# Final layer norm of the token rows: first tile's scale and shift moved to GpSimd, VectorE centring released by the matmul semaphore, output stores reordered

A Trainium2 kernel in raw Bass, reviewed for correctness before it was run.

## The reference

~~~python
import jax
import jax.numpy as jnp
from jax import lax
import numpy as np
D_MODEL = 1024
BATCH = 1
SEQ = 256
DEPTH = 2
DEC_BATCH = 1
DEC_SEQ = 64
PAST_LEN = 256
CHUNK = 64
D_MIX = D_MODEL
CONV_DIM = D_MIX // 2
CONV_W = 3
GLA_HEADS = 4
GLA_DV = D_MIX - CONV_DIM
GLA_HEAD_V = GLA_DV // GLA_HEADS
GLA_HEAD_K = GLA_HEAD_V // 2
GLA_QK = GLA_HEADS * GLA_HEAD_K
GATE_RANK = 16
GATE_TEMP = 16.0
D_FF = 3584
N_EXPERTS = 8
TOP_K = 2
N_DENSE = (DEPTH + 1) // 2
N_MOE = DEPTH // 2
ALPHA = (2 * DEPTH) ** 0.25
BETA = (8 * DEPTH) ** -0.25
LN_EPS = 1e-5
IN_COLS = 3 * CONV_DIM + 2 * GLA_QK + 2 * GLA_DV + GATE_RANK
IN_SPLITS = (CONV_DIM, 2 * CONV_DIM, 3 * CONV_DIM, 3 * CONV_DIM + GLA_QK, 3 * CONV_DIM + 2 * GLA_QK,
             3 * CONV_DIM + 2 * GLA_QK + GLA_DV, 3 * CONV_DIM + 2 * GLA_QK + 2 * GLA_DV)
kernel_name = "hymba_conv_gla_deepnorm_stream_step"
def _layer_norm(x, g, b):
    xf = x.astype(jnp.float32)
    mu = jnp.mean(xf, axis=-1, keepdims=True)
    var = jnp.mean(jnp.square(xf - mu), axis=-1, keepdims=True)
    y = (xf - mu) * lax.rsqrt(var + LN_EPS) * g.astype(jnp.float32) + b.astype(jnp.float32)
    return y.astype(x.dtype)
def _short_conv(u, buf, w):
    T = u.shape[1]
    u_ext = jnp.concatenate([buf.astype(u.dtype), u], axis=1)
    out = u_ext[:, 0:T] * w[0]
    for i in range(1, CONV_W):
        out = out + u_ext[:, i:i + T] * w[i]
    return out, u_ext[:, T:]
def _gla_chunked(q, k, v, log_a, s0):
    B, T, H, DK = q.shape
    DV = v.shape[-1]
    L = min(CHUNK, T)
    NC = T // L
    f32 = jnp.float32
    q = q.astype(f32).reshape(B, NC, L, H, DK)
    k = k.astype(f32).reshape(B, NC, L, H, DK)
    v = v.astype(f32).reshape(B, NC, L, H, DV)
    b = jnp.cumsum(log_a.astype(f32).reshape(B, NC, L, H, DK), axis=2)
    b_last = b[:, :, -1:]
    qg = q * jnp.exp(b)
    kg = k * jnp.exp(-b)
    kd = k * jnp.exp(b_last - b)
    causal = jnp.tril(jnp.ones((L, L), dtype=bool))
    scores = jnp.einsum('bnihk,bnjhk->bnhij', qg, kg)
    scores = jnp.where(causal, scores, 0.0)
    o_intra = jnp.einsum('bnhij,bnjhv->bnihv', scores, v)
    d_state = jnp.einsum('bnjhk,bnjhv->bnhkv', kd, v)
    decay = jnp.exp(b_last[:, :, 0])
    def step(s, inp):
        dec, ds = inp
        return dec[..., None] * s + ds, s
    s_final, s_prev = lax.scan(step, s0.astype(f32),
                               (jnp.moveaxis(decay, 1, 0), jnp.moveaxis(d_state, 1, 0)))
    s_prev = jnp.moveaxis(s_prev, 0, 1)
    o_inter = jnp.einsum('bnihk,bnhkv->bnihv', qg, s_prev)
    o = (o_intra + o_inter).reshape(B, T, H, DV)
    return o, s_final
def _mixer(x, conv_buf, gla_s, w_in, w_alpha2, b_alpha, conv_w, gla_norm_g, w_out):
    B, T, _ = x.shape
    proj = x @ w_in
    cb, cc, ch, q, k, v, g, a_lr = jnp.split(proj, IN_SPLITS, axis=-1)
    conv_out, new_buf = _short_conv(cc * ch, conv_buf, conv_w)
    y_conv = cb * conv_out
    log_a = jax.nn.log_sigmoid((a_lr @ w_alpha2 + b_alpha).astype(jnp.float32)) / GATE_TEMP
    qh = q.reshape(B, T, GLA_HEADS, GLA_HEAD_K) * (GLA_HEAD_K ** -0.5)
    kh = k.reshape(B, T, GLA_HEADS, GLA_HEAD_K)
    vh = v.reshape(B, T, GLA_HEADS, GLA_HEAD_V)
    ah = log_a.reshape(B, T, GLA_HEADS, GLA_HEAD_K)
    o, new_s = _gla_chunked(qh, kh, vh, ah, gla_s)
    o = o * lax.rsqrt(jnp.mean(jnp.square(o), axis=-1, keepdims=True) + LN_EPS) * gla_norm_g.astype(jnp.float32)
    y_gla = o.reshape(B, T, GLA_DV).astype(x.dtype) * jax.nn.silu(g)
    out = jnp.concatenate([y_conv, y_gla], axis=-1) @ w_out
    return out, new_buf, new_s
def _swiglu(x, w_gate, w_up, w_down):
    return (jax.nn.silu(x @ w_gate) * (x @ w_up)) @ w_down
def _moe(x, router, w_gate, w_up, w_down):
    B, T, D = x.shape
    xf = x.reshape(B * T, D)
    logits = (xf @ router).astype(jnp.float32)
    top_v, top_i = lax.top_k(logits, TOP_K)
    gates = jax.nn.softmax(top_v, axis=-1)
    combine = jnp.sum(jax.nn.one_hot(top_i, N_EXPERTS, dtype=jnp.float32) * gates[..., None], axis=1)
    combine = combine.astype(x.dtype)
    y = jnp.zeros_like(xf)
    for e in range(N_EXPERTS):
        y = y + combine[:, e:e + 1] * _swiglu(xf, w_gate[e], w_up[e], w_down[e])
    return y.reshape(B, T, D)
def _trunk(x, conv_bufs, gla_states, ln_mix_g, ln_mix_b, w_in, w_alpha2, b_alpha, conv_w, gla_norm_g,
           w_out, ln_ffn_g, ln_ffn_b, ffn_w_gate, ffn_w_up, ffn_w_down, moe_router, moe_w_gate,
           moe_w_up, moe_w_down):
    new_states = []
    new_bufs = []
    for l in range(DEPTH):
        m, nb, ns = _mixer(x, conv_bufs[l], gla_states[l], w_in[l], w_alpha2[l], b_alpha[l], conv_w[l],
                           gla_norm_g[l], w_out[l])
        x = _layer_norm(ALPHA * x + m, ln_mix_g[l], ln_mix_b[l])
        if l % 2 == 0:
            f = _swiglu(x, ffn_w_gate[l // 2], ffn_w_up[l // 2], ffn_w_down[l // 2])
        else:
            f = _moe(x, moe_router[l // 2], moe_w_gate[l // 2], moe_w_up[l // 2], moe_w_down[l // 2])
        x = _layer_norm(ALPHA * x + f, ln_ffn_g[l], ln_ffn_b[l])
        new_states.append(ns)
        new_bufs.append(nb)
    return x, jnp.stack(new_states), jnp.stack(new_bufs)
def setup_inputs(seed: int = 0) -> dict:
    key = jax.random.key(seed)
    ks = jax.random.split(key, 24)
    f32 = jnp.float32
    def nrm(k, shape, scale):
        return jax.random.normal(k, shape, f32) * scale
    return {
        "x_prompt": nrm(ks[0], (BATCH, SEQ, D_MODEL), 1.0),
        "x_sample": nrm(ks[1], (DEC_BATCH, DEC_SEQ, D_MODEL), 1.0),
        "cache_conv": nrm(ks[2], (DEPTH, DEC_BATCH, CONV_W - 1, CONV_DIM), 1.0),
        "state_gla": nrm(ks[3], (DEPTH, DEC_BATCH, GLA_HEADS, GLA_HEAD_K, GLA_HEAD_V), 0.5),
        "ln_mix_g": 1.0 + nrm(ks[4], (DEPTH, D_MODEL), 0.02),
        "ln_mix_b": nrm(ks[5], (DEPTH, D_MODEL), 0.02),
        "w_in": nrm(ks[6], (DEPTH, D_MODEL, IN_COLS), D_MODEL ** -0.5),
        "w_alpha2": nrm(ks[7], (DEPTH, GATE_RANK, GLA_QK), GATE_RANK ** -0.5),
        "b_alpha": nrm(ks[8], (DEPTH, GLA_QK), 0.1),
        "conv_w": nrm(ks[9], (DEPTH, CONV_W, CONV_DIM), CONV_W ** -0.5),
        "gla_norm_g": 1.0 + nrm(ks[10], (DEPTH, GLA_HEAD_V), 0.02),
        "w_out": nrm(ks[11], (DEPTH, D_MIX, D_MODEL), BETA * D_MIX ** -0.5),
        "ln_ffn_g": 1.0 + nrm(ks[12], (DEPTH, D_MODEL), 0.02),
        "ln_ffn_b": nrm(ks[13], (DEPTH, D_MODEL), 0.02),
        "ffn_w_gate": nrm(ks[14], (N_DENSE, D_MODEL, D_FF), D_MODEL ** -0.5),
        "ffn_w_up": nrm(ks[15], (N_DENSE, D_MODEL, D_FF), D_MODEL ** -0.5),
        "ffn_w_down": nrm(ks[16], (N_DENSE, D_FF, D_MODEL), BETA * D_FF ** -0.5),
        "moe_router": nrm(ks[17], (N_MOE, D_MODEL, N_EXPERTS), D_MODEL ** -0.5),
        "moe_w_gate": nrm(ks[18], (N_MOE, N_EXPERTS, D_MODEL, D_FF), D_MODEL ** -0.5),
        "moe_w_up": nrm(ks[19], (N_MOE, N_EXPERTS, D_MODEL, D_FF), D_MODEL ** -0.5),
        "moe_w_down": nrm(ks[20], (N_MOE, N_EXPERTS, D_FF, D_MODEL), BETA * D_FF ** -0.5),
    }
def reference(x_prompt, x_sample, cache_conv, state_gla, ln_mix_g, ln_mix_b, w_in, w_alpha2, b_alpha,
              conv_w, gla_norm_g, w_out, ln_ffn_g, ln_ffn_b, ffn_w_gate, ffn_w_up, ffn_w_down,
              moe_router, moe_w_gate, moe_w_up, moe_w_down):
    weights = (ln_mix_g, ln_mix_b, w_in, w_alpha2, b_alpha, conv_w, gla_norm_g, w_out, ln_ffn_g,
               ln_ffn_b, ffn_w_gate, ffn_w_up, ffn_w_down, moe_router, moe_w_gate, moe_w_up, moe_w_down)
    n_prompt = x_prompt.shape[0]
    conv0 = jnp.zeros((DEPTH, n_prompt, CONV_W - 1, CONV_DIM), x_prompt.dtype)
    gla0 = jnp.zeros((DEPTH, n_prompt, GLA_HEADS, GLA_HEAD_K, GLA_HEAD_V), jnp.float32)
    y_prompt, state_gla_prompt, cache_conv_prompt = _trunk(x_prompt, conv0, gla0, *weights)
    y_sample, state_gla_sample, cache_conv_sample = _trunk(x_sample, cache_conv, state_gla, *weights)
    return (y_prompt, y_sample, state_gla_prompt, cache_conv_prompt, state_gla_sample, cache_conv_sample)
_drawn_inputs = setup_inputs
def setup_inputs(seed=0):
    import zlib
    import numpy as np
    out = dict(_drawn_inputs(seed))
    spreads = {}
    factors = {'gla_norm_g': 6.596}
    for name, (base, spread) in spreads.items():
        noise = np.random.default_rng([zlib.crc32(name.encode()), seed]).standard_normal(out[name].shape)
        drawn = base * np.exp(spread * noise) if base else spread * noise
        out[name] = jnp.asarray(drawn.astype(out[name].dtype))
    for name, factor in factors.items():
        out[name] = (out[name] * factor).astype(out[name].dtype)
    return out
~~~

## The kernel before

This version passed the check below.

Parts that the change does not touch are left out, as marked.

~~~python
from contextlib import ExitStack
import concourse.bass as bass
from concourse import mybir
F32 = mybir.dt.float32
F32R = mybir.dt.float32r
I32 = mybir.dt.int32
ALU = mybir.AluOpType
ACT = mybir.ActivationFunctionType
AXX = mybir.AxisListType.X
P = 128
UNIT = 2048
RAW = 6
SPLIT = 3
AHEAD = SPLIT - 1
LN_EPS = 1e-5
LOG_EXP = "natural_log_exp_and_others"
def hybrid_stream_step(nc, x_prompt, x_sample, cache_conv, state_gla, ln_mix_g, ln_mix_b, w_in, w_alpha2,
                       b_alpha, conv_w, gla_norm_g, w_out, ln_ffn_g, ln_ffn_b, ffn_w_gate, ffn_w_up,
                       ffn_w_down, moe_router, moe_w_gate, moe_w_up, moe_w_down,
                       y_prompt, y_sample, state_prompt, cache_prompt, state_sample, cache_sample):
    DEPTH, D, IN_COLS = w_in.shape
    SEQ, DEC = x_prompt.shape[1], x_sample.shape[1]
    T = SEQ + DEC
    _, _, HEADS, DK, DV = state_gla.shape
    CONV_W, CONV = conv_w.shape[1:]
    RANK = w_alpha2.shape[1]
    F = ffn_w_gate.shape[2]
    E = moe_router.shape[2]
    ALPHA = (2 * DEPTH) ** 0.25
    GATE_TEMP = 16.0
    CHUNK = 64
    KT = D // P
    TT = -(-T // P)
    TOK = [min(P, T - P * t) for t in range(TT)]
    NCH = T // CHUNK
    LAST = SEQ // CHUNK
    PAIRS = HEADS * DK // P
    VT = HEADS * DV // P
    CT = CONV // P
    FC = F // 512
    assert DEPTH == 2 and D == 1024 and T == 320 and DEC == CHUNK and SEQ % CHUNK == 0
    assert DV == P and DK == 64 and HEADS == 4 and CONV == 512 and F % 512 == 0 and CONV_W == 3
    CB, CC, CH = 0, CONV, 2 * CONV
    Q = 3 * CONV
    K = Q + HEADS * DK
    V = K + HEADS * DK
    G = V + HEADS * DV
    AL = G + HEADS * DV
    IN_UNITS = [Q, K, V, V + 256, G, G + 256, CC, CH, CC + 256, CH + 256, CB, CB + 256]
    TQ, TK, TV, TG = 0, 2, 4, 8
    TCC, TCH, TCB = (12, 16), (14, 18), (20, 22)
    assert (TQ, TV, TG, TCC[0], TCH[0]) == (0, CT, 2 * CT, 3 * CT, 3 * CT + 2)
    U_IN = [0, 58]
    U_OUT = [12, 70]
    U_FFN = 16
    U_MOE = 74
    PER_CHUNK = 6
    assert PER_CHUNK % RAW == 0 and PER_CHUNK % SPLIT == 0
    assert U_IN[1] == U_FFN + PER_CHUNK * FC
    MORE = 4
    BASE = E // 2 - 1
    STATIC = 2 * BASE
    SLOTS = STATIC + MORE + 2
    ROOM = SLOTS - STATIC
    SRC = 2 * E + 2
    PC = 2 * FC
# ... lines 67 to 83 left out
    PAIR, FINAL = pair_steps(False), pair_steps(True)
    UNITS = [s for s in PAIR if s[0] in ("gate", "up", "down")]
    assert UNITS == [s for s in FINAL if s[0] in ("gate", "up", "down")]
    PER_PAIR = len(UNITS)
    PER_JOBS = len(PAIR) - PER_PAIR
    LAST_JOBS = len(FINAL) - PER_PAIR
    assert PER_PAIR % RAW == 0 and PER_PAIR % SPLIT == 0 and PER_JOBS % 2 == 0
    ctx = ExitStack()
    with ctx:
        def sb(name, shape, dt=F32):
            return ctx.enter_context(nc.sbuf_tensor(name, shape, dt))
        def sem(name):
            return ctx.enter_context(nc.semaphore(name))
# ... lines 97 to 110 left out
        N_PRM = 4 * DEPTH * KT + DEPTH * PAIRS + DEPTH * CONV_W * CT + DEPTH + DEPTH * (CONV_W - 1) * CT
        prm = sb("prm", [P, N_PRM])
        LRC = 2 * RANK
# ... lines 114 to 131 left out
        def sbe(name, shape, dt=F32):
            return early.enter_context(nc.sbuf_tensor(name, shape, dt))
# ... lines 134 to 136 left out
        def sbm(name, shape, dt=F32):
            return mix.enter_context(nc.sbuf_tensor(name, shape, dt))
# ... lines 139 to 152 left out
        CVW = T + CONV_W - 1
# ... lines 154 to 157 left out
        S_NEW = LAST + 1
# ... lines 159 to 163 left out
        y_split = over_proj.enter_context(nc.sbuf_tensor("y_split", [P, 16, T], F32R))
        over_proj.close()
        dense = ExitStack()
        def sbd(name, shape, dt=F32):
            return dense.enter_context(nc.sbuf_tensor(name, shape, dt))
# ... lines 169 to 176 left out
        def sbl(name, shape, dt=F32):
            return late.enter_context(nc.sbuf_tensor(name, shape, dt))
        def sbx(stack, name, shape, dt=F32):
            return stack.enter_context(nc.sbuf_tensor(name, shape, dt))
# ... lines 181 to 191 left out
        acc_s.close()
        y_out = sbl("y_out", [P, TT, D])
        pair_s = ExitStack()
        xg = sbx(pair_s, "xg", [P, KT, 2, 2 * P], F32R)
# ... lines 196 to 237 left out
        ctl = sbl("ctl", [1, 16], I32)
        rs_tok = sbl("rs_tok", [P, TT])
        acc_sum = sbl("acc_sum", [P, TT])
        ys_sums = sbl("ys_sums", [P, 4])
# ... lines 242 to 245 left out
        pick_g = x[:, :, :].rearrange("p k t -> p (k t)")[:, 2 * D:2 * D + TT * P].rearrange("p (t s) -> p t s", t=TT)
        gb_rows = x[:, :, :].rearrange("p k t -> p (k t)")[:, 0:2 * D].rearrange("p (a d) -> p a d", a=2)
        y_park = nc.dram_tensor("y_park", [SLOTS * P, D], F32).ap()
        ps = [ctx.enter_context(nc.psum_tensor(f"ps{b}", [P, 512], F32)) for b in range(8)]
        raw_landed = [sem(f"raw_landed{r}") for r in range(RAW)]
        hi_ready, lo_ready, unit_used = sem("hi_ready"), sem("lo_ready"), sem("unit_used")
        prm_landed, small_landed, state_landed, half_landed = (sem(n) for n in (
            "prm_landed", "small_landed", "state_landed", "half_landed"))
        x_landed = [sem(f"x_landed{t}") for t in range(TT)]
        const_step, const_ready = sem("const_step"), sem("const_ready")
        lr_split = sem("lr_split")
        prm_turned, prm_ready, x_turned = sem("prm_turned"), sem("prm_ready"), sem("x_turned")
        x_ready, xh_ready, xl_ready = sem("x_ready"), sem("xh_ready"), sem("xl_ready")
        tile_done = sem("tile_done")
        summed, sq_summed, squared, mean_done, msq_done, mean_sq, var_step, ln_var, rstd_ready, centered, scaled = (
            sem(n) for n in ("summed", "sq_summed", "squared", "mean_done", "msq_done", "mean_sq", "var_step", "ln_var",
                             "rstd_ready", "centered", "scaled"))
        by_layer = lambda name: [sem(f"{name}{l}") for l in range(DEPTH)]
        proj_ready, lr_done, lr_ready, z_done, gate_act, gate_dve = (by_layer(n) for n in (
            "proj_ready", "lr_done", "lr_ready", "z_done", "gate_act", "gate_dve"))
        kd_turned, v_turned, kd_read, v_read, score_done, score_read = (by_layer(n) for n in (
            "kd_turned", "v_turned", "kd_read", "v_read", "score_done", "score_read"))
        ds_done, st_step, o_done, o_read, o_sq, ms_done, ms_act, og_step = (by_layer(n) for n in (
            "ds_done", "st_step", "o_done", "o_read", "o_sq", "ms_done", "ms_act", "og_step"))
        silu_done, cv_step, y_conv, rows_ready, rows_turned, rowsT_ready, yh_ready, yl_ready, r_ready = (
            by_layer(n) for n in ("silu_done", "cv_step", "y_conv", "rows_ready", "rows_turned", "rowsT_ready",
                                  "yh_ready", "yl_ready", "r_ready"))
        d_silu, d_hid, d_hh, d_hl, d_added = (sem(n) for n in ("d_silu", "d_hid", "d_hh", "d_hl", "d_added"))
        lg_done, xt_done, xth_ready, xtl_ready, rt_step, rt_exp, pos_done, ctl_ready = (sem(n) for n in (
            "lg_done", "xt_done", "xth_ready", "xtl_ready", "rt_step", "rt_exp", "pos_done",
            "ctl_ready"))
        pick_ready, xg_hi_ready, gb_landed = sem("pick_ready"), sem("xg_hi_ready"), sem("gb_landed")
        job_done, job_read, m_silu, m_hid, hT_hi_ready = (sem(n) for n in (
            "job_done", "job_read", "m_silu", "m_hid", "hT_hi_ready"))
        ys_ready, ys_done, ys_hi_ready, ys_lo_ready = (sem(n) for n in (
            "ys_ready", "ys_done", "ys_hi_ready", "ys_lo_ready"))
        y_parked, last_parked, rows_known, acc_ready, combined, acc_hi_ready, acc_lo_ready = (sem(n) for n in (
            "y_parked", "last_parked", "rows_known", "acc_ready", "combined", "acc_hi_ready",
            "acc_lo_ready"))
        y_fetched = [[sem(f"y_fetched{m}_{t}") for t in range(TT)] for m in range(2)]
        gT_hi_ready = sem("gT_hi_ready")
        r_tok, sum_ready, mean_tok, mean_ready, sq_tok, ln_tok, rs_ready, z_ready = (sem(n) for n in (
            "r_tok", "sum_ready", "mean_tok", "mean_ready", "sq_tok", "ln_tok", "rs_ready", "z_ready"))
        y_ready, y_stored, stored = sem("y_ready"), sem("y_stored"), sem("stored")
        def slot(t, n, ring, a):
            return t[:, (n % ring) * UNIT:(n % ring + 1) * UNIT].rearrange("p (a c) -> p a c", a=a)
        def flat(t, n, ring):
            return t[:, (n % ring) * UNIT:(n % ring + 1) * UNIT]
        def part(t, n, ring, h):
            return flat(t, n, ring)[:, UNIT // 2 * h:UNIT // 2 * h + UNIT // 2]
        def upto(n, i, per):
            return n if i is None else i * per + n
        ST_STEPS = 1 + PAIRS * (NCH - 1)
        LAYER_STORES = 2 + 2 * PAIRS
        GD_Q, GD_KD = 7, 8
        TD_IN, TD_OUT = [0, 68], [12, 80]
        TD_FFN, TD_CHUNK = 16, 7
        UNITS_OUT = 4
        BUSY = {"x lands": 5, "x tile": 2, "first unit": 5, "norm": 19, "last chunk": 8, "first gather": 14}
        RT_LOGITS, RT_SEL, RT_DIFF = 4, 14, 19
        XT_ORDER = [1, 2, 3, 4, 5, 0]
        SMALL_LOADS = 4
        GATHERS = KT // 2
        OUT_BANKS = [(0, 1), (2, 3), (6, 7)]
        N_AT = 4
        Y_ORDER = [4, 5, 6, 7, 0, 1, 2, 3]
        HEAD = 3
        X_EARLY = 6
        X_BANK = [4, 5, 6, 7, 2, 3, 4, 5]
# ... lines 315 to 324 left out
        def _(sp):
            def load(n, src, a, i=None, per=0):
                if n >= RAW:
                    sp.wait_ge(lo_ready, upto(2 * (n - RAW + 1), i, 2 * per))
                sp.dma_start(slot(raw, n, RAW, a), src).then_inc(raw_landed[n % RAW], 16)
            def layer_units(l, between, loaded=0):
                for j, col in enumerate(IN_UNITS):
# ... lines 332 to 338 left out
            def parameters():
                row = 0
                for v, rows_of in ((ln_mix_g, "l (k p) -> (l k) p"), (ln_mix_b, "l (k p) -> (l k) p"),
# ... lines 342 to 344 left out
                    src = v if v is gla_norm_g else v.rearrange(rows_of, p=P)
                    sp.dma_start(prow[row:row + src.shape[0], :], src).then_inc(prm_landed, 16)
                    row += src.shape[0]
                sp.dma_start(w_lr[:], w_in[:, :, AL:AL + RANK].rearrange("l (k p) r -> p l k r", p=P)
                              ).then_inc(small_landed, 16)
                for part in range(2):
                    sp.dma_start(w_a2[RANK * part:RANK * part + RANK, :, :], w_alpha2.rearrange("l r c -> r l c")
                                 ).then_inc(small_landed, 16)
                sp.dma_start(w_rt[:], moe_router[0].rearrange("(k p) e -> p k e", p=P)).then_inc(small_landed, 16)
            def given_states():
                for l in range(DEPTH):
                    for h in range(PAIRS):
                        sp.dma_start(given[:, l, h, :], state_gla[l, 0, 2 * h:2 * h + 2].rearrange(
                            "a k v -> (a k) v")).then_inc(state_landed, 16)
            for t in range(TT):
                src = x_prompt[0, P * t:P * t + P, :] if t < TT - 1 else x_sample[0]
                sp.dma_start(x_in[0:TOK[t], t, :], src).then_inc(x_landed[t], 16)
            for h, landed in enumerate((half_landed, raw_landed[0])):
                k = slice(KT // 2 * h, KT // 2 * h + KT // 2)
                src = w_in[0, P * k.start:P * k.stop, IN_UNITS[0]:IN_UNITS[0] + 256]
                sp.dma_start(slot(raw, 0, RAW, KT)[:, k, :], src.rearrange("(k p) c -> p k c", p=P)).then_inc(landed, 16)
            layer_units(0, {2: parameters, RAW: given_states}, 1)
            with sp.Fori(0, FC) as c:
                for j in range(4):
                    w = (ffn_w_gate, ffn_w_up)[j % 2]
                    col = sp.snap(c * 512 + (j // 2) * 256)
                    load(U_FFN + j, w[0, :, bass.ds(col, 256)].rearrange("(k p) c -> p k c", p=P), KT, c, PER_CHUNK)
                for j in range(2):
                    row = sp.snap(c * 512)
                    load(U_FFN + 4 + j, ffn_w_down[0, bass.ds(row, 512), 512 * j:512 * j + 512].rearrange(
                        "(k p) c -> p k c", p=P), 4, c, PER_CHUNK)
            layer_units(1, {})
            def pair_units(i, experts):
                for j, (part, c, half) in enumerate(UNITS):
                    e, c = experts[c // FC], c % FC
                    if part == "down":
                        src = moe_w_down[0, bass.ds(e, 1), 512 * c + 256 * half:512 * c + 256 * half + 256, :].rearrange(
                            "e (k p) d -> p (e k) d", p=P)
                        load(U_MOE + j, src, 2, i, PER_PAIR)
                    else:
                        w = moe_w_gate if part == "gate" else moe_w_up
                        src = w[0, bass.ds(e, 1), 512 * half:512 * half + 512, 512 * c:512 * c + 512].rearrange(
                            "e (k p) d -> p (e k) d", p=P)
                        load(U_MOE + j, src, 4, i, PER_PAIR)
            with sp.Fori(0, BASE) as i:
                pair_units(i, (sp.snap(i * 2), sp.snap(i * 2 + 1)))
            sp.wait_ge(xt_done, 2 * TT)
            for a, v in enumerate((ln_ffn_g, ln_ffn_b)):
                sp.dma_start(gb_rows[:, a, :], v[DEPTH - 1:DEPTH, :].to_broadcast([P, D])).then_inc(gb_landed, 16)
            sp.wait_ge(ctl_ready, 1)
            pairs = sp.value_load(ctl[0:1, N_AT:N_AT + 1], min_val=BASE, max_val=BASE + MORE // 2)
            with sp.If(pairs > BASE):
                with sp.Fori(BASE, pairs) as i:
                    e = [sp.value_load(ctl[0:1, bass.ds(i * 2 - (STATIC - a), 1)], min_val=0, max_val=E - 1)
                         for a in range(2)]
                    pair_units(i, e)
            pair_units(pairs, (E - 2, E - 1))
            for t in range(TT):
                for half in range(2):
                    cols = slice(D // 2 * half, D // 2 * half + D // 2)
                    sp.wait_ge(y_ready, 2 * t + half + 1)
                    dst = y_prompt[0, P * t:P * t + P, cols] if t < TT - 1 else y_sample[0, :, cols]
                    sp.dma_start(dst, y_out[0:TOK[t], t, cols]).then_inc(y_stored, 16)
            sp.wait_ge(y_stored, 16 * 2 * TT)
        @block.gpsimd
        def _(pool):
            done = 0
            def const(ins):
                nonlocal done
                done += 1
                ins.then_inc(const_step, 1)
                pool.wait_ge(const_step, done)
            const(pool.memset(ident[:], 0.0))
            const(pool.affine_select(out=ident[:], in_=ident[:], compare_op=ALU.not_equal, fill=1.0, base=0,
                                     pattern=[[-1, P]], channel_multiplier=1))
            const(pool.memset(mean_d[:], 1.0 / D))
            const(pool.memset(mean_v[:], 1.0 / DV))
            const(pool.memset(ones[:], 1.0))
            const(pool.memset(cst[:, 0:1], LN_EPS))
            const(pool.memset(cst[:, 1:2], 1.0))
            const(pool.memset(keep[:], 1.0))
            const(pool.memset(keep[:].rearrange("p (c t) -> p c t", t=CHUNK)[:, :, 0:1], 0.0))
            const(pool.affine_select(out=before[:], in_=ones[:], compare_op=ALU.is_gt, fill=0.0, base=0,
                                     pattern=[[1, P]], channel_multiplier=-1))
            const(pool.memset(lower_e[:], 1.0))
# ... lines 430 to 451 left out
            def store(dst, src):
                pool.dma_start(dst, src).then_inc(stored, 16)
            for l in range(DEPTH):
                pool.wait_ge(rowsT_ready[l], 1)
# ... lines 456 to 469 left out
            pool.wait_ge(ctl_ready, 1)
            pairs = pool.value_load(ctl[0:1, N_AT:N_AT + 1], min_val=BASE, max_val=BASE + MORE // 2)
            def park(i, a, parked):
                pool.wait_ge(ys_ready, upto(2 * a + 3, i, 4))
                row = pool.snap(i * (2 * P) + a * P)
                pool.dma_start(y_park[bass.ds(row, P), :], ys[:]).then_inc(parked, 16)
            def fetch(m, y):
                for t in range(TT):
                    n = TOK[t]
                    pool.indirect_dma_start(out=y[0:n, t, :], out_offset=None, in_=y_park[:, :],
                                            in_offset=bass.IndirectOffsetOnAxis(ap=row_i[0:n, m, t:t + 1], axis=0)
                                            ).then_inc(y_fetched[m][t], 16)
            with pool.Fori(0, pairs) as i:
                park(i, 0, y_parked)
                park(i, 1, y_parked)
                pool.wait_ge(y_parked, upto(48, i, 32))
            pool.wait_ge(rows_known, 1)
            fetch(0, y_1)
            park(pairs, 0, last_parked)
            pool.wait_ge(last_parked, 16)
            fetch(1, y_2)
            for t in range(TT):
                pool.wait_ge(y_fetched[1][t], 16)
            pool.wait_ge(stored, 16 * LAYER_STORES * DEPTH)
        @block.tensor
        def _(pe):
            def split_product(out, pairs, start, stop):
                for j, (wh, wl, hi, lo) in enumerate(pairs):
                    pe.matmul(out, wh, hi, start=start and j == 0, stop=False)
                    pe.matmul(out, wh, lo, start=False, stop=False)
                    mm = pe.matmul(out, wl, hi, start=False, stop=stop and j == len(pairs) - 1)
                return mm
            def two_tiles(n, wait_input, order=range(KT), hi=None, lo=None):
                for j, k in enumerate(order):
                    wait_input(j)
                    for half in range(2):
                        cols = slice(P * half, P * half + P)
                        pair = (slot(whi, n, SPLIT, KT)[:, k, cols], slot(wlo, n, SPLIT, KT)[:, k, cols],
                                hi(k) if hi else x_hi(k), lo(k) if lo else x_lo(k))
                        mm = split_product(ps[half][:, 0:T], [pair], j == 0, j == KT - 1)
                        if j == KT - 1:
                            mm.then_inc(unit_used, 2) if half else mm.then_inc(tile_done, 1)
            def x_hi(k):
                return xh[:, k, :]
            def x_lo(k):
                return xl[:, k, :]
            def by_tile(n, a, half, hi=x_hi, lo=x_lo):
                cols = slice(P * half, P * half + P)
                return [(slot(whi, n, SPLIT, a)[:, k, cols], slot(wlo, n, SPLIT, a)[:, k, cols],
                         hi(k), lo(k)) for k in range(KT)]
            def keep_busy(n, bank=ps[7]):
# ... lines 521 to 564 left out
            def mixer(l):
# ... lines 566 to 585 left out
                def scores():
# ... lines 587 to 591 left out
                    for par in range(2):
                        r = slice(DK * par, DK * par + DK)
                        for n, (t, h) in enumerate((t, h) for t in range(2) for h in range(par, HEADS, 2)):
                            mm = pe.matmul(ps[4 + par][:, P * n:P * n + P], kg[r, h // 2, P * t:P * t + P],
                                           proj[r, TQ + h // 2, P * t:P * t + P], start=True, stop=True)
                        mm.then_inc(score_done[l], 1)
                def chunk_state(c, bank, at):
                    r = slice(CHUNK * (c % 2), CHUNK * (c % 2) + CHUNK)
                    for h in range(HEADS):
                        o = slice(DK * (h % 2), DK * (h % 2) + DK)
                        col = at + DV * (h // 2)
                        mm = pe.matmul(bank[o, col:col + DV], kd_t[r, c // 2, DK * h:DK * h + DK],
                                       v_tok[r, c // 2, DV * h:DV * h + DV], start=True, stop=True)
                    return mm
                def states():
                    for par in range(2):
                        pe.wait_ge(score_read[l], par + 1)
                        r = slice(DK * par, DK * par + DK)
                        for n, h in enumerate(range(par, HEADS, 2)):
                            mm = pe.matmul(ps[4 + par][0:DEC, CHUNK * n:CHUNK * n + CHUNK], kg[r, h // 2, 2 * P:T],
# ... lines 612 to 620 left out
                def outputs():
# ... lines 622 to 627 left out
                    for c in range(1, NCH):
                        cols = slice(CHUNK * c, CHUNK * c + CHUNK)
                        for h in range(HEADS):
                            r = slice(DK * (h % 2), DK * (h % 2) + DK)
                            s = given[r, l, h // 2, :] if c == LAST else state[r, h // 2, c, :]
                            mm = pe.matmul(ps[4 + h][:, cols], s, proj[r, TQ + h // 2, cols],
                                           start=False, stop=c == NCH - 1)
                            if c == NCH - 1:
# ... lines 636 to 834 left out
            HALVES = [slice(512 * d, 512 * d + 512) for d in range(2)]
# ... lines 836 to 853 left out
            def combine():
                def newest(d, t):
                    out, tokens = ps[OUT_BANKS[t][d]][:], slice(P * t, P * t + P)
                    pe.matmul(out, gT_hi[:, tokens], ys_hi[:, HALVES[d]], start=False, stop=False)
                    pe.matmul(out, gT_lo[:, tokens], ys_hi[:, HALVES[d]], start=False, stop=False)
                    pe.matmul(out, gT_hi[:, tokens], ys_lo[:, HALVES[d]], start=False, stop=True).then_inc(r_tok, 1)
                pe.wait_ge(ys_lo_ready, 1)
                for t in range(TT):
# ... lines 862 to 885 left out
        def _(act):
            def round_unit(n, i=None, per=0):
                act.wait_ge(raw_landed[n % RAW], upto(16 * (n // RAW + 1), i, 16 * (per // RAW)))
                if n < U_MOE:
# ... lines 890 to 935 left out
            def mixer(l):
# ... lines 937 to 1014 left out
                if l:
                    act.wait_ge(stored, 16 * LAYER_STORES * l)
                act.activation(rowsT[:], ps[6][0:2 * (CONV_W - 1) * CT, 0:P], ACT.Copy).then_inc(rowsT_ready[l], 1)
                norm(2 * l, o_mix_b, l == 0)
# ... lines 1019 to 1115 left out
            def final_norm():
                act.wait_ge(mean_ready, 1)
                for t in range(TT):
                    n = TOK[t]
                    for d in range(2):
                        act.wait_ge(r_tok, TT * d + t + 1)
                        act.activation(hm[0:n, d, :], ps[OUT_BANKS[t][d]][0:n, :], ACT.Square,
                                       bias=neg_mean[0:n, t:t + 1], accum_out=sq_sums[0:n, t, d:d + 1]).then_inc(sq_tok, 1)
                    act.wait_ge(sq_tok, 3 * t + 2)
                    act.activation(eps_1[0:n, t:t + 1], sq_sums[0:n, t, 1:2], ACT.Identity, bias=cst[0:n, 0:1],
                                   scale=1.0 / D).then_inc(sq_tok, 1)
                    act.wait_ge(sq_tok, 3 * t + 3)
                    act.activation(rs_tok[0:n, t:t + 1], sq_sums[0:n, t, 0:1], ACT.Ln, bias=eps_1[0:n, t:t + 1],
                                   scale=1.0 / D).then_inc(ln_tok, 1)
                    act.wait_ge(ln_tok, t + 1)
                    act.activation(rs_tok[0:n, t:t + 1], rs_tok[0:n, t:t + 1], ACT.Exp, scale=-0.5
                                   ).then_inc(rs_ready, 1)
            mixer(0)
            dense_mixer()
# ... lines 1135 to 1145 left out
        def _(dve):
            def rest_unit(n, i=None, per=0):
                if n < U_MOE:
                    dve.wait_ge(hi_ready, upto(2 * (n + 1), i, 2 * per))
# ... lines 1150 to 1201 left out
            def norm(stage, o_g, o_b, split):
# ... lines 1203 to 1206 left out
                dve.wait_ge(var_step, 2 * stage + 1)
                dve.tensor_scalar(sq[:, 2, :], sq[:, 2, :], 0.0, None, ALU.max).then_inc(var_step, 1)
                def center(k):
                    dve.tensor_tensor(x[:, k, :], x[:, k, :], ps[4][:, 0:T], ALU.subtract).then_inc(centered, 1)
# ... lines 1211 to 1231 left out
            def mixer(l):
# ... lines 1233 to 1273 left out
                def state_chain():
# ... lines 1275 to 1281 left out
                    if l:
                        dve.wait_ge(stored, 16 * LAYER_STORES * l)
                    dve.wait_ge(ds_done[l], 2)
                    dve.tensor_copy(state[:, :, 1, :], ps[6][:, 0:256].rearrange("p (h v) -> p h v", h=PAIRS)
# ... lines 1286 to 1453 left out
            def router():
                n = 0
                def xt_rest(first, end):
                    for m in range(first, end):
# ... lines 1458 to 1461 left out
                        dve.tensor_tensor(xt_lo[0:TOK[t], t, cols], ps[2 + j][0:TOK[t], :],
                                          xt_hi[0:TOK[t], t, cols].bitcast(F32), ALU.subtract).then_inc(xtl_ready, 1)
                def read_gather(g):
                    dve.wait_ge(xg_hi_ready, g + 1)
                    lo_of_pair(g, ps[6 + g % 2])
                def step(ins):
# ... lines 1468 to 1471 left out
                    return n
                dve.wait_ge(stored, 16 * LAYER_STORES * DEPTH)
                step(dve.memset(lg[:], 0.0))
                rest_unit(U_MOE + AHEAD)
# ... lines 1476 to 1513 left out
            def tables(c, step):
# ... lines 1515 to 1531 left out
                elif c == 1:
# ... lines 1533 to 1535 left out
                    for j in range(2):
                        step(dve.tensor_scalar(src_on[:, E * j:E * j + E], over_n[:, 0:E], float(P * (j + 1)), None,
                                               ALU.is_gt))
                    step(dve.tensor_tensor_scan(over_n[:], ones[:, 0:2 * E], src_on[:, 0:2 * E], 0.0, ALU.mult, ALU.add))
                elif c == 2:
                    step(dve.tensor_scalar(src_at[:, 0:2 * E], over_n[:], -1.0, None, ALU.add))
                    step(dve.tensor_scalar(over_k[:, 0:1], total, 0.0, None, ALU.is_gt))
                    step(dve.scalar_tensor_tensor(out=over_k[:, 0:1], in0=total, scalar=2.0, in1=over_k[:, 0:1],
                                                  op0=ALU.is_gt, op1=ALU.add))
                    step(dve.tensor_scalar(src_at[:, 2 * E:2 * E + 1], over_k[:, 0:1], 2.0, None, ALU.mult))
                    step(dve.tensor_scalar(src_at[:, 2 * E + 1:SRC], over_k[:, 0:1], 2.0, 1.0, ALU.mult, ALU.add))
                elif c == 3:
# ... lines 1548 to 1550 left out
                elif c == 4:
                    step(dve.tensor_tensor(wide4[:, 0], slot_of[:], exp_no[:].unsqueeze(1).to_broadcast(shape), ALU.mult))
                    step(dve.tensor_reduce(ctl_f[:, 0:MORE], wide4[:, 0, 0:MORE], AXX, ALU.add))
                    step(dve.tensor_scalar(ctl_f[:, N_AT:N_AT + 1], over_k[:, 0:1], float(BASE), None, ALU.add))
                    dve.tensor_copy(ctl[0:1, 0:N_AT + 1], ctl_f[0:1, 0:N_AT + 1]).then_inc(ctl_ready, 1)
                elif c == 5:
                    for j in range(2):
                        step(dve.tensor_scalar(qsh[:, :, E * j:E * j + E], qpos[:], float(-P * (j + 1)), None, ALU.add))
                        step(dve.tensor_copy(csh[:, :, E * j:E * j + E], comb[:]))
                    step(dve.tensor_copy(qsh[:, :, 2 * E:SRC], qpos[:, :, STATIC:E]))
# ... lines 1561 to 1568 left out
            def make_pick(i):
                at = slice(2 * i, 2 * i + 2) if isinstance(i, int) else bass.ds(i * 2, 2)
                full = [P, TT, 2, P]
                dve.tensor_tensor(pick[:], slot_no[:].unsqueeze(1).unsqueeze(1).to_broadcast(full),
                                  q_tab[:, :, at].unsqueeze(3).to_broadcast(full), ALU.is_equal).then_inc(pick_ready, 1)
            def rows_of_tokens(c, step):
# ... lines 1575 to 1577 left out
                if c == 0:
                    step(dve.tensor_scalar(over_k[:, 1:2], over_k[:, 0:1], float(2 * P), float(2 * P * BASE), ALU.mult,
                                           ALU.add))
                    step(dve.tensor_scalar(row_in[:], q_tab[:], 1.0, None, ALU.is_ge))
                    step(dve.scalar_tensor_tensor(out=row_in[:], in0=q_tab[:], scalar=float(P), in1=row_in[:],
                                                  op0=ALU.is_le, op1=ALU.mult))
# ... lines 1584 to 1595 left out
                elif c == 2:
                    step(dve.tensor_reduce(gate_2, row_in[:], AXX, ALU.add))
                    step(dve.tensor_reduce(gate_1, g_tab[:], AXX, ALU.add))
                    step(dve.tensor_tensor(gate_1, gate_1, gate_2, ALU.subtract))
                    step(dve.tensor_scalar(in_6[:], qpos[:, :, E - 2], 1.0, None, ALU.is_ge))
                    step(dve.scalar_tensor_tensor(out=in_6[:], in0=qpos[:, :, E - 2], scalar=float(P), in1=in_6[:],
                                                  op0=ALU.is_le, op1=ALU.mult))
# ... lines 1603 to 1615 left out
            def combine(m, y, t):
# ... lines 1617 to 1620 left out
                dve.scalar_tensor_tensor(out=acc[0:n, t, :], in0=y[0:n, t, :], scalar=gate_at[0:n, m, t:t + 1],
                                         in1=acc[0:n, t, :], op0=ALU.mult, op1=ALU.add,
                                         accum_out=acc_sum[0:n, t:t + 1] if m else None).then_inc(combined, 1)
            def pair(i, steps, step, first=False):
                last = steps is FINAL
# ... lines 1626 to 1663 left out
                        dve.tensor_tensor(gT_lo[:, 0:T], bank[:, 0:T], gT_hi[:, 0:T].bitcast(F32), ALU.subtract
                                          ).then_inc(job_read, 1)
                    else:
                        dve.wait_ge(xg_hi_ready, upto(GATHERS + c + 1, i, GATHERS))
                        lo_of_pair(c, bank)
            def final_norm():
                halves = [slice(512 * d, 512 * d + 512) for d in range(2)]
                for d, cols in enumerate(halves):
                    dve.wait_ge(ys_hi_ready, d + 1)
                    dve.scalar_tensor_tensor(out=ys_lo[:, cols], in0=ps[4 + d][:], scalar=1.0,
                                             in1=ys_hi[:, cols].bitcast(F32), op0=ALU.mult, op1=ALU.subtract,
                                             accum_out=ys_sums[:, 2 + d:3 + d]).then_inc(ys_lo_ready, 1)
                dve.wait_ge(ys_lo_ready, 2)
                dve.tensor_reduce(ys_sum[:], ys_sums[:], AXX, ALU.add).then_inc(sum_ready, 1)
                dve.tensor_scalar(acc_sum[:], acc_sum[:], -1.0 / D, None, ALU.mult).then_inc(sum_ready, 1)
                dve.wait_ge(sum_ready, 2)
                dve.wait_ge(mean_tok, 1)
                dve.scalar_tensor_tensor(out=neg_mean[:], in0=ps[4][:, 0:TT], scalar=-1.0 / D, in1=acc_sum[:],
                                         op0=ALU.mult, op1=ALU.add).then_inc(mean_ready, 1)
                dve.wait_ge(mean_ready, 1)
                dve.wait_ge(gb_landed, 32)
                def centered_rows(t):
                    n = TOK[t]
                    for d, cols in enumerate(halves):
                        dve.wait_ge(sq_tok, 3 * t + d + 1)
                        dve.scalar_tensor_tensor(out=y_out[0:n, t, cols], in0=ps[OUT_BANKS[t][d]][0:n, :],
                                                 scalar=neg_mean[0:n, t:t + 1], in1=gb_rows[0:n, 0, cols], op0=ALU.add,
                                                 op1=ALU.mult).then_inc(z_ready, 1)
                def finished(t):
                    n = TOK[t]
                    dve.wait_ge(rs_ready, t + 1)
                    dve.wait_ge(z_ready, 2 * t + 2)
                    for d, cols in enumerate(halves):
                        dve.scalar_tensor_tensor(out=y_out[0:n, t, cols], in0=y_out[0:n, t, cols],
                                                 scalar=rs_tok[0:n, t:t + 1], in1=gb_rows[0:n, 1, cols], op0=ALU.mult,
                                                 op1=ALU.add).then_inc(y_ready, 1)
                centered_rows(0)
                for t in range(TT):
                    if t + 1 < TT:
                        centered_rows(t + 1)
                    finished(t)
            mixer(0)
            dense_mixer()
            mixer(1)
            step = router()
            pair(0, PAIR, step, first=True)
            dve.wait_ge(ctl_ready, 1)
            pairs = dve.value_load(ctl[0:1, N_AT:N_AT + 1], min_val=BASE, max_val=BASE + MORE // 2)
            pair(1, PAIR, step)
            with dve.Fori(2, pairs) as i:
                pair(i, PAIR, step)
            pair(pairs, FINAL, step)
            final_norm()
_INS = ["x_prompt", "x_sample", "cache_conv", "state_gla", "ln_mix_g", "ln_mix_b", "w_in", "w_alpha2", "b_alpha",
        "conv_w", "gla_norm_g", "w_out", "ln_ffn_g", "ln_ffn_b", "ffn_w_gate", "ffn_w_up", "ffn_w_down",
        "moe_router", "moe_w_gate", "moe_w_up", "moe_w_down"]
def kernel(**inputs):
    import numpy as np
    import concourse.bacc as bacc
    from concourse.bass_utils import run_bass_kernel_spmd
    nc = bacc.Bacc("TRN2", target_bir_lowering=False, num_devices=1)
    arrays, args = {}, []
    for name in _INS:
        a = np.ascontiguousarray(inputs[name])
        arrays[f"in_{name}"] = a
        args.append(nc.dram_tensor(f"in_{name}", a.shape, mybir.dt.from_np(a.dtype), kind="ExternalInput").ap())
# ... lines 1730 to 1734 left out
    for i, shape in enumerate(shapes):
        args.append(nc.dram_tensor(f"out_{i}", shape, F32, kind="ExternalOutput").ap())
# ... lines 1737 to 1740 left out
~~~

## The change

The change shortens the tail of the kernel after the last expert's product. VectorE centres each token tile behind a wait for the product in PSUM, without waiting for ScalarE's square sums of that tile. It finishes only tiles 1 and 2. GpSimd, idle by then, applies the reciprocal deviation and the bias to tile 0 in two steps, and the sync engine stores the tiles in the order 1, 0, 2 under separate semaphores.

~~~diff
--- before.py
+++ after.py
@@ -285,9 +285,10 @@
         y_fetched = [[sem(f"y_fetched{m}_{t}") for t in range(TT)] for m in range(2)]
         gT_hi_ready = sem("gT_hi_ready")
         r_tok, sum_ready, mean_tok, mean_ready, sq_tok, ln_tok, rs_ready, z_ready = (sem(n) for n in (
             "r_tok", "sum_ready", "mean_tok", "mean_ready", "sq_tok", "ln_tok", "rs_ready", "z_ready"))
-        y_ready, y_stored, stored = sem("y_ready"), sem("y_stored"), sem("stored")
+        y_ready, y_scaled, y_first, y_stored, stored = (sem(n) for n in (
+            "y_ready", "y_scaled", "y_first", "y_stored", "stored"))
         def slot(t, n, ring, a):
             return t[:, (n % ring) * UNIT:(n % ring + 1) * UNIT].rearrange("p (a c) -> p a c", a=a)
         def flat(t, n, ring):
             return t[:, (n % ring) * UNIT:(n % ring + 1) * UNIT]
@@ -398,12 +399,15 @@
                     e = [sp.value_load(ctl[0:1, bass.ds(i * 2 - (STATIC - a), 1)], min_val=0, max_val=E - 1)
                          for a in range(2)]
                     pair_units(i, e)
             pair_units(pairs, (E - 2, E - 1))
-            for t in range(TT):
+            for t in (1, 0, 2):
                 for half in range(2):
                     cols = slice(D // 2 * half, D // 2 * half + D // 2)
-                    sp.wait_ge(y_ready, 2 * t + half + 1)
+                    if t:
+                        sp.wait_ge(y_ready, 2 * (t - 1) + half + 1)
+                    else:
+                        sp.wait_ge(y_first, half + 1)
                     dst = y_prompt[0, P * t:P * t + P, cols] if t < TT - 1 else y_sample[0, :, cols]
                     sp.dma_start(dst, y_out[0:TOK[t], t, cols]).then_inc(y_stored, 16)
             sp.wait_ge(y_stored, 16 * 2 * TT)
         @block.gpsimd
@@ -490,8 +494,18 @@
             fetch(1, y_2)
             for t in range(TT):
                 pool.wait_ge(y_fetched[1][t], 16)
             pool.wait_ge(stored, 16 * LAYER_STORES * DEPTH)
+            pool.wait_ge(gb_landed, 32)
+            pool.wait_ge(rs_ready, 1)
+            for d in range(2):
+                cols = slice(512 * d, 512 * d + 512)
+                pool.wait_ge(z_ready, d + 1)
+                pool.tensor_scalar(y_out[:, 0, cols], y_out[:, 0, cols], rs_tok[:, 0:1], None, ALU.mult
+                                   ).then_inc(y_scaled, 1)
+                pool.wait_ge(y_scaled, d + 1)
+                pool.tensor_tensor(y_out[:, 0, cols], y_out[:, 0, cols], gb_rows[:, 1, cols], ALU.add
+                                   ).then_inc(y_first, 1)
         @block.tensor
         def _(pe):
             def split_product(out, pairs, start, stop):
                 for j, (wh, wl, hi, lo) in enumerate(pairs):
@@ -1684,9 +1698,9 @@
                 dve.wait_ge(gb_landed, 32)
                 def centered_rows(t):
                     n = TOK[t]
                     for d, cols in enumerate(halves):
-                        dve.wait_ge(sq_tok, 3 * t + d + 1)
+                        dve.wait_ge(r_tok, TT * d + t + 1)
                         dve.scalar_tensor_tensor(out=y_out[0:n, t, cols], in0=ps[OUT_BANKS[t][d]][0:n, :],
                                                  scalar=neg_mean[0:n, t:t + 1], in1=gb_rows[0:n, 0, cols], op0=ALU.add,
                                                  op1=ALU.mult).then_inc(z_ready, 1)
                 def finished(t):
@@ -1697,12 +1711,12 @@
                         dve.scalar_tensor_tensor(out=y_out[0:n, t, cols], in0=y_out[0:n, t, cols],
                                                  scalar=rs_tok[0:n, t:t + 1], in1=gb_rows[0:n, 1, cols], op0=ALU.mult,
                                                  op1=ALU.add).then_inc(y_ready, 1)
                 centered_rows(0)
-                for t in range(TT):
-                    if t + 1 < TT:
-                        centered_rows(t + 1)
-                    finished(t)
+                centered_rows(1)
+                finished(1)
+                centered_rows(2)
+                finished(2)
             mixer(0)
             dense_mixer()
             mixer(1)
             step = router()
~~~

## The check

The check is the build for the chip, then a run in the instruction-level simulator with its race detector on. The run must end, and the outputs must be finite and agree with the reference within bounds. The ways it can end:

A. it passes
B. a data race: two accesses to the same memory (SBUF, PSUM or DRAM) that nothing orders, a PSUM bank conflict among them
C. a semaphore race: a wait that different increments can meet, or an increment or clear that is not ordered with a wait and can change what the wait sees
D. deadlock or hang: instructions wait on each other for ever, whether the build finds the cycle, the simulator stops, or the run times out
E. NaN or inf turns up in an output or on the way
F. wrong values: finite, but they differ from the reference by more than the check allows
G. a read of memory that was never written or still holds another tile's data, or an access out of bounds
H. the build refuses the kernel: no space, an operand or instruction that the hardware rules do not allow, or a check of the builder such as low-precision accumulation
I. the chip stops the program with an error

## The review, before the run

**Least trusted place: the new wait in `centered_rows`.** It was `dve.wait_ge(sq_tok, 3 * t + d + 1)` and is now `dve.wait_ge(r_tok, TT * d + t + 1)`.
- ScalarE's `final_norm` waits for the same `r_tok` value, then runs `act.activation(hm[0:n, d, :], ps[OUT_BANKS[t][d]][0:n, :], ACT.Square, ...)`.
- VectorE now takes `in0=ps[OUT_BANKS[t][d]][0:n, :]` under the same release. Both engines also leave `mean_ready` at 1.
- For t=0, d=0, nothing orders ScalarE's read of bank 0 against VectorE's read of bank 0. They cover the same 128 partitions and 512 columns.
- Each read lasts several hundred nanoseconds and both start at about the same moment, so they overlap in time as well as lacking an order. Bank 1 follows in the same way. VectorE can then run ahead into tile 1, since ScalarE still has Identity, Ln and Exp to run for tile 0.
- No data depends on the order, because both are reads. The Trainium skill's page "PSUM — Partial Sum Buffer" says that two engines on one bank and quadrant collide even when both read, and that wrong data can result.
- The old wait served only this purpose: the centring uses neither `sq_sums` nor `hm`. (This is beside the `r_tok` count that it implied, which the new wait keeps.) Removing it removes the only edge between the two readers. A detector that covers bank conflicts should stop here. If it ignores read against read, the arithmetic is unaffected in simulation.

**PE against VectorE.** The `sq_tok` wait implied the same `r_tok` count, so the accumulated product is still complete before VectorE reads it. The d=1 wait for t=0 is 4, and the later d=0 wait for t=1 is 2, which is already met. Safe.

**`y_out[:, 0, :]`.**
- VectorE writes each half and raises `z_ready` to 1 and 2. GpSimd waits with `pool.wait_ge(z_ready, d + 1)`.
- VectorE no longer calls `finished(0)`, so there is no second writer.
- GpSimd's add waits for its own multiply through `y_scaled` at 1, then 2. This also covers the Q7 cores.
- SP's store waits for `y_first` at 1, then 2. Safe.

**`rs_tok` and `gb_rows`.** GpSimd waits for `rs_ready` at 1, which is ScalarE's Exp for tile 0. Later Exps write other columns. `gb_landed` at 32 is the full total of the two loads. Safe.

**Counts.**
- `y_ready` rises to 4, two for tile 1 and two for tile 2. SP waits for 1, 2 and then 3, 4 through `2 * (t - 1) + half + 1`.
- There are still six stores, so `y_stored` reaches 96, equal to `16 * 2 * TT`.
- `z_ready` is 4 before `finished(1)` and 6 before `finished(2)`, matching `2 * t + 2`. `y_ready` and `z_ready` are each raised by one engine in order.

**Deadlock.** GpSimd waits for events from ScalarE, VectorE and SP's earlier loads. None of them waits for GpSimd's new work except SP's tile 0 store. Storing tile 1 first needs only VectorE and ScalarE. No cycle.

**Storage reuse.** `y_out` takes space released by `acc_s`. The first write to it still follows `r_tok` at 1, as before, so the new wait does not advance it past the reads of the accumulator.

**Build.** The GpSimd operands are all in SBUF, fp32, with 128 partitions and a `[P, 1]` scalar. There are two more semaphores; the visible total is about 147.

**Numerics.** `y * rs + b` in two fp32 instructions matches the fused form within rounding. Tile 0 has all 128 rows, so slicing with `:` is right. No unwritten bytes are read.

Chances: A 25%, B 67%, C 2%, D 1%, E 1%, F 1%, G 1%, H 2%, I 0%.

Forecast: B

## The result

The version failed with a data race.

~~~text
PsumBankConflict: PSUM bank conflict (core 0): DVE READ(ps0) and the earlier Activation READ(ps0) both use PSUM bank 0, partitions 0-31, and nothing orders them: the earlier instruction is Activation instruction #1147 and engine DVE is only synchronized with Activation instructions through #1146. Two engines may not access one 2048-byte PSUM bank within the same 32-partition quadrant at the same time, reads included and whether or not their bytes overlap (here partitions 0-127 on Activation and 0-127 on DVE): the bank is one single-ported RAM per partition and the hardware does not arbitrate. On trn2 the NEFF runs to completion and NRT reports TRAINIUM_NC_ERROR_TYPE_PSUM_COLLISION (NRT_EXEC_COMPLETED_WITH_ERR, code 1004), a colliding read can return corrupted data and a colliding Activation or DVE write is mostly dropped; measured for every pairing of a PE write, an Activation read or write and a DVE read or write in one block, clean across quadrants and across banks. Order the two with a semaphore wait, or put them on different banks. (neuron-cc's scheduler fences such pairs, in a pass concourse does not run; Tile serializes the accesses to each PSUM bank.)
Prior Instruction I-14490 : ACT Activation wait:S[r_tok]>=1 out=[dt.float32@hm_set:[[1024, 128], [1, 512]], dt.float32@sq_sums_set:[[6, 128], [1, 1]]] in=[dt.float32@ps0_set:[[512, 128], [1, 512]], dt.float32@neg_mean_set:[[3, 128], [1, 1]], 1, 0] func=ActivationFunctionType.Square  update:S[sq_tok]++1
Current Instruction I-18028 : DVE TensorScalarPtr wait:S[r_tok]>=1 out=[dt.float32@y_out_set:[[3072, 128], [1, 512]]] in=[dt.float32@ps0_set:[[512, 128], [1, 512]], dt.float32@neg_mean_set:[[3, 128], [1, 1]], dt.float32@x_set:[[2560, 128], [1, 512]]] op0=AluOpType.add reverse0=False op1=AluOpType.mult reverse1=False apply_transpose=False is_tensor_scalar_addr=False is_scalar_tensor_tensor=True is_tensor_tensor_scan=False negate_second_output=False  update:S[z_ready]++1
~~~

## The repair

A later version passed the same check. Against the failing version:

~~~diff
--- before.py
+++ after.py
@@ -302,18 +302,19 @@
         TD_IN, TD_OUT = [0, 68], [12, 80]
         TD_FFN, TD_CHUNK = 16, 7
         UNITS_OUT = 4
         BUSY = {"x lands": 5, "x tile": 2, "first unit": 5, "norm": 19, "last chunk": 8, "first gather": 14}
         RT_LOGITS, RT_SEL, RT_DIFF = 4, 14, 19
         XT_ORDER = [1, 2, 3, 4, 5, 0]
         SMALL_LOADS = 4
         GATHERS = KT // 2
         OUT_BANKS = [(0, 1), (2, 3), (6, 7)]
+        Z_ORDER = [(2, 0), (0, 0), (0, 1), (2, 1), (1, 0), (1, 1)]
         N_AT = 4
         Y_ORDER = [4, 5, 6, 7, 0, 1, 2, 3]
         HEAD = 3
         X_EARLY = 6
         X_BANK = [4, 5, 6, 7, 2, 3, 4, 5]
         def og_tile(k):
             if k >= CT:
                 return og[:, k - CT, :]
             return proj[:, TCB[k // 2] + k % 2, :]
@@ -493,19 +494,19 @@
             pool.wait_ge(last_parked, 16)
             fetch(1, y_2)
             for t in range(TT):
                 pool.wait_ge(y_fetched[1][t], 16)
             pool.wait_ge(stored, 16 * LAYER_STORES * DEPTH)
             pool.wait_ge(gb_landed, 32)
             pool.wait_ge(rs_ready, 1)
             for d in range(2):
                 cols = slice(512 * d, 512 * d + 512)
-                pool.wait_ge(z_ready, d + 1)
+                pool.wait_ge(z_ready, Z_ORDER.index((0, d)) + 1)
                 pool.tensor_scalar(y_out[:, 0, cols], y_out[:, 0, cols], rs_tok[:, 0:1], None, ALU.mult
                                    ).then_inc(y_scaled, 1)
                 pool.wait_ge(y_scaled, d + 1)
                 pool.tensor_tensor(y_out[:, 0, cols], y_out[:, 0, cols], gb_rows[:, 1, cols], ALU.add
                                    ).then_inc(y_first, 1)
         @block.tensor
         def _(pe):
             def split_product(out, pairs, start, stop):
                 for j, (wh, wl, hi, lo) in enumerate(pairs):
@@ -1127,18 +1128,20 @@
                         act.activation(gT_hi[:, 0:T], bank[:, 0:T], ACT.Copy).then_inc(gT_hi_ready, 1)
                     else:
                         hi_of_pair(c, bank)
             def final_norm():
                 act.wait_ge(mean_ready, 1)
                 for t in range(TT):
                     n = TOK[t]
                     for d in range(2):
                         act.wait_ge(r_tok, TT * d + t + 1)
+                        if t == TT - 1:
+                            act.wait_ge(z_ready, Z_ORDER.index((t, d)) + 1)
                         act.activation(hm[0:n, d, :], ps[OUT_BANKS[t][d]][0:n, :], ACT.Square,
                                        bias=neg_mean[0:n, t:t + 1], accum_out=sq_sums[0:n, t, d:d + 1]).then_inc(sq_tok, 1)
                     act.wait_ge(sq_tok, 3 * t + 2)
                     act.activation(eps_1[0:n, t:t + 1], sq_sums[0:n, t, 1:2], ACT.Identity, bias=cst[0:n, 0:1],
                                    scale=1.0 / D).then_inc(sq_tok, 1)
                     act.wait_ge(sq_tok, 3 * t + 3)
                     act.activation(rs_tok[0:n, t:t + 1], sq_sums[0:n, t, 0:1], ACT.Ln, bias=eps_1[0:n, t:t + 1],
                                    scale=1.0 / D).then_inc(ln_tok, 1)
                     act.wait_ge(ln_tok, t + 1)
@@ -1690,37 +1693,38 @@
                 dve.wait_ge(ys_lo_ready, 2)
                 dve.tensor_reduce(ys_sum[:], ys_sums[:], AXX, ALU.add).then_inc(sum_ready, 1)
                 dve.tensor_scalar(acc_sum[:], acc_sum[:], -1.0 / D, None, ALU.mult).then_inc(sum_ready, 1)
                 dve.wait_ge(sum_ready, 2)
                 dve.wait_ge(mean_tok, 1)
                 dve.scalar_tensor_tensor(out=neg_mean[:], in0=ps[4][:, 0:TT], scalar=-1.0 / D, in1=acc_sum[:],
                                          op0=ALU.mult, op1=ALU.add).then_inc(mean_ready, 1)
                 dve.wait_ge(mean_ready, 1)
                 dve.wait_ge(gb_landed, 32)
-                def centered_rows(t):
-                    n = TOK[t]
-                    for d, cols in enumerate(halves):
+                def centered_rows(t, d):
+                    n, cols = TOK[t], halves[d]
+                    if t == TT - 1:
                         dve.wait_ge(r_tok, TT * d + t + 1)
-                        dve.scalar_tensor_tensor(out=y_out[0:n, t, cols], in0=ps[OUT_BANKS[t][d]][0:n, :],
-                                                 scalar=neg_mean[0:n, t:t + 1], in1=gb_rows[0:n, 0, cols], op0=ALU.add,
-                                                 op1=ALU.mult).then_inc(z_ready, 1)
+                    else:
+                        dve.wait_ge(sq_tok, 3 * t + d + 1)
+                    dve.scalar_tensor_tensor(out=y_out[0:n, t, cols], in0=ps[OUT_BANKS[t][d]][0:n, :],
+                                             scalar=neg_mean[0:n, t:t + 1], in1=gb_rows[0:n, 0, cols], op0=ALU.add,
+                                             op1=ALU.mult).then_inc(z_ready, 1)
                 def finished(t):
                     n = TOK[t]
                     dve.wait_ge(rs_ready, t + 1)
-                    dve.wait_ge(z_ready, 2 * t + 2)
+                    dve.wait_ge(z_ready, 2 * TT)
                     for d, cols in enumerate(halves):
                         dve.scalar_tensor_tensor(out=y_out[0:n, t, cols], in0=y_out[0:n, t, cols],
                                                  scalar=rs_tok[0:n, t:t + 1], in1=gb_rows[0:n, 1, cols], op0=ALU.mult,
                                                  op1=ALU.add).then_inc(y_ready, 1)
-                centered_rows(0)
-                centered_rows(1)
+                for t, d in Z_ORDER:
+                    centered_rows(t, d)
                 finished(1)
-                centered_rows(2)
                 finished(2)
             mixer(0)
             dense_mixer()
             mixer(1)
             step = router()
             pair(0, PAIR, step, first=True)
             dve.wait_ge(ctl_ready, 1)
             pairs = dve.value_load(ctl[0:1, N_AT:N_AT + 1], min_val=BASE, max_val=BASE + MORE // 2)
             pair(1, PAIR, step)
~~~

## Which parts matter

Each of these was run through the same check:

- only the part of the repair at lines 311 to 311 (from `N_AT = 4`) of the failing version: failed with a data race, as before
- only the part of the repair at lines 1709 to 1709 (from `dve.wait_ge(z_ready, 2 * t + 2)`) of the failing version: failed with a data race, as before
- the repair without its part at lines 502 to 502 (from `pool.wait_ge(z_ready, d + 1)`) of the failing version: failed with a data race ("RaceCondition: Single-core race (core 0) / READ(y_out) without proper synchronization with prior op WRITE(y_out) which is DVE instruction #1405, but this READ is only synchronized with DVE instructions through #1404. / Prior Instruction I-18032 : DVE TensorScalarPtr wait:S[sq_tok]>=1 out=[dt.float32@y_out_set:[[3072, 128], [1, 512]]] in=[dt.float32@ps0_set:[[512, 128], [1, 512]], dt.float32@neg_mean_set:[[3, 128], [1, 1]], dt.float32@x_set:[[2560, 128], [1, 512]]] op0=AluOpType.add reverse0=False op1=AluOpType.mult reverse1=False apply_transpose=False is")
- the repair without its part at lines 1136 to 1136 (from `act.activation(hm[0:n, d, :], ps[OUT_BANKS[t][d]][0:n, :], ACT.Square,`) of the failing version: failed with a data race ("PsumBankConflict: PSUM bank conflict (core 0): Activation READ(ps6) and the earlier DVE READ(ps6) both use PSUM bank 6, partitions 0-31, and nothing orders them: the earlier instruction is DVE instruction #1404 and engine Activation is only synchronized with DVE instructions through #1403. Two engines may not access one 2048-byte PSUM bank within the same 32-partition quadrant at the same time, reads included and whether or not their bytes overlap (here partitions 0-63 on DVE and 0-63 on Activation): the bank is one single-ported RAM per partition and th")
- the repair without its part at lines 1709 to 1709 (from `dve.wait_ge(z_ready, 2 * t + 2)`) of the failing version: failed with a data race ("RaceCondition: Single-core race (core 0) / READ(y_out) without proper synchronization with prior op WRITE(y_out) which is DVE instruction #1408, but this READ is only synchronized with DVE instructions through #1407. / Prior Instruction I-18038 : DVE TensorScalarPtr wait:S[sq_tok]>=4 out=[dt.float32@y_out_set+1024:[[3072, 128], [1, 512]]] in=[dt.float32@ps2_set:[[512, 128], [1, 512]], dt.float32@neg_mean_set+1:[[3, 128], [1, 1]], dt.float32@x_set:[[2560, 128], [1, 512]]] op0=AluOpType.add reverse0=False op1=AluOpType.mult reverse1=False apply_transpose=F")

## Why

**The fault.** The line at fault is the new wait in VectorE's `centered_rows`, `dve.wait_ge(r_tok, TT * d + t + 1)`, which replaced `dve.wait_ge(sq_tok, 3 * t + d + 1)`.

ScalarE's `final_norm` waits for the same count, `act.wait_ge(r_tok, TT * d + t + 1)`. It then squares out of `ps[OUT_BANKS[t][d]][0:n, :]`. VectorE's centring reads the same slice.

For t=0, d=0 both waits are `r_tok` at 1, and `OUT_BANKS[0][0]` is bank 0. Both engines have also waited for `mean_ready` at 1, which orders neither read against the other. The matmul's increment therefore releases two readers of one bank, and no semaphore runs from one to the other.

The old wait supplied that edge. The two squares of tile t raise `sq_tok` to 3t+1 and 3t+2, and the Identity raises it to 3t+3. Waiting for 3t+d+1 therefore meant that the square of that bank had completed.

**The message.** It names this pair. The Activation with `wait:S[r_tok]>=1` reads `ps0` and raises `sq_tok`. The DVE instruction with `wait:S[r_tok]>=1` reads `ps0` into `y_out` and raises `z_ready`. VectorE is synchronised with ScalarE only through #1146, and the square is #1147. The tool stopped at this first pair. By the code, the other five (tile, half) pairs also had no edge between their two reads.

**What the repair does.** It orders every bank, in one direction or the other.
- Tiles 0 and 1: `centered_rows` waits for `sq_tok` again, so ScalarE reads first.
- Tile 2: VectorE reads first on `r_tok`, and ScalarE's square now waits for `z_ready` at `Z_ORDER.index((t, d)) + 1`, which is 1 and 4. Without this wait the run fails on `ps6`, with VectorE's #1404 as the earlier reader.

These are real orderings by completion semaphores, so the repair cures the conflict.

**Parts needed because of the reordering.** `Z_ORDER` changes which centring each `z_ready` value stands for.
- GpSimd's wait becomes 2 and 3 for the halves of tile 0. With the old 1 and 2, the first wait is met by (2, 0), and the run fails on `y_out` against #1405, the centring of (0, 0).
- `finished` waits for `2 * TT`, which is 6. With the old `2 * t + 2`, tile 1 waits for 4, which is (2, 1). The run fails against #1408, the `ps2` centring of (1, 0), the fifth in `Z_ORDER`.

These two waits repair nothing in the failing version. The second one alone left the race as before, and so did the `Z_ORDER` definition alone.

**Smallest repair.** Restore `dve.wait_ge(sq_tok, 3 * t + d + 1)` in the failing version and keep the rest (not run). The version before had that wait and passed. The rewritten `centered_rows` was not run on its own.

**No part in the fault.** The GpSimd scale and shift, `y_scaled`, `y_first` and the store order 1, 0, 2 all remain in the version that passed, with only GpSimd's `z_ready` count changed to follow `Z_ORDER`.

## On a chip

Yes, it can do harm: the Trainium skill's page "PSUM — Partial Sum Buffer" reports that a ScalarE read with a VectorE read on one bank and quadrant raised the collision error in every measured execute, and that colliding reads mostly return wrong data. In the pair that the message names, both reads cover all 128 partitions and 512 columns and are released by the same semaphore value, so an overlap is likely. How often this kernel would collide was not run on a chip.

## The review in hindsight

The review was right, in both letter and place. The deciding step was to put the new wait beside ScalarE's and see one value releasing both: "For t=0, d=0, nothing orders ScalarE's read of bank 0 against VectorE's read of bank 0."

It did not stop at the fact that neither instruction writes the bank. It asked what the old wait was for, and answered "The old wait served only this purpose: the centring uses neither `sq_sums` nor `hm`." That showed that a wait on ScalarE's results, which the centring never uses, was carrying the bank order.

Its clearances of `z_ready`, `y_ready`, `y_first` and the GpSimd path fit the evidence. Those parts survive in the version that passed, with counts altered only because the centring order was changed.

The one hedge, "If it ignores read against read", was settled by the run: the detector counts reads against reads.

## What to carry to other kernels

When a wait is loosened or moved to an earlier event, list every instruction on another engine that touches the same PSUM bank and quadrant, reads included, and find the semaphore that orders each pair. A wait whose data the instruction never uses may be the only thing keeping two readers of a bank apart. When the order of the increments on a shared semaphore changes, recompute every wait on it: two waits left at their old counts each left a read of `y_out` without proper synchronization with its write.
